# A change to a kernel

A Trainium2 kernel in raw Bass. Each change is traced through the code before it is run; then its result is given, and at the end why.

## The inputs

From the reference program:

~~~python
D_MODEL = 1024
BATCH = 1
SEQ = 512
DEPTH = 2
N_MIXERS = 2
N_GDN_LAYERS = (DEPTH + N_MIXERS - 1) // N_MIXERS
N_MLA_LAYERS = DEPTH // N_MIXERS
GDN_HEADS = 8
GDN_HEAD_DIM = 128
GDN_KEY_DIM = GDN_HEADS * GDN_HEAD_DIM
GDN_VALUE_DIM = GDN_HEADS * GDN_HEAD_DIM
GDN_CONV = 4
GDN_CHUNK = 64
GDN_IN = 2 * GDN_KEY_DIM + 2 * GDN_VALUE_DIM + 2 * GDN_HEADS
MLA_HEADS = 8
MLA_NOPE = 128
MLA_ROPE = 64
MLA_V = 128
MLA_Q_RANK = 384
MLA_KV_RANK = 256
MLA_IN = MLA_Q_RANK + MLA_KV_RANK + MLA_ROPE
ROPE_THETA = 10000.0
Q_BLOCK = 128
D_FF = ((8 * D_MODEL + 3 * 256 - 1) // (3 * 256)) * 256
N_MOD = 6
EPS = 1e-6
CHUNK = 64
MEM_LEN = 256
NEG_INF = -1e30
A_Q_HEADS = 8
A_KV_HEADS = 2
A_HEAD_DIM = 64
A_WINDOW = 128
A_WIN_CHUNKS = A_WINDOW // CHUNK
A_WIDTH = A_Q_HEADS * A_HEAD_DIM
B_HEADS = 4
B_KEY_DIM = 128
B_VAL_DIM = 128
B_WIDTH = B_HEADS * B_VAL_DIM
ROT_BASE = 10000.0
C_WIDTH = D_MODEL
C_CONV = 3
X_HEADS = 4
X_HEAD_DIM = D_MODEL // X_HEADS
ODD_IN = 4 * C_WIDTH
def setup_inputs(seed=0):
    out = dict(first_inputs(seed))
    for name, value in second_inputs(seed + 1).items():
        if name != "x":
            out[name + "_2"] = value
    return out
def setup_inputs(seed=0):
    import zlib
    import numpy as np
    out = dict(_drawn_inputs(seed))
    spreads = {}
    factors = {'gdn_norm_g': 3.212,
     'mla_q_norm_g': 8.0,
     'mla_kv_norm_g': 6.393,
     'e_norm_2': 5.453,
     'e_sink_2': 64.0,
     'o_norm_2': 17.451,
     'o_conv_b_2': 64.0,
     'c_norm_2': 8.0,
     'c_mem_norm_2': 8.0,
     'final_norm_2': 29.912}
    for name, (base, spread) in spreads.items():
        noise = np.random.default_rng([zlib.crc32(name.encode()), seed]).standard_normal(out[name].shape)
        drawn = base * np.exp(spread * noise) if base else spread * noise
        out[name] = __import__('jax').numpy.asarray(drawn.astype(out[name].dtype))
    for name, factor in factors.items():
        out[name] = (out[name] * factor).astype(out[name].dtype)
    return out
~~~

## The kernel

This version passes the check below. Parts that the changes do not touch are left out, as marked.

~~~python
from contextlib import ExitStack, contextmanager
import numpy as np
import concourse.bass as bass
from concourse import mybir
ALU = mybir.AluOpType
ACT = mybir.ActivationFunctionType
AX_X = mybir.AxisListType.X
F32 = mybir.dt.float32
F32R = mybir.dt.float32r
I32 = mybir.dt.int32
P = 128
T = 512
TT = T // P
D = 1024
KD = D // P
FF = 2816
FK = FF // P
HALF = FK // 2
MEM = 256
EPS = 1e-6
NEG = -1e30
SILU = "silu_and_others"
LN_EXP = "natural_log_exp_and_others"
CHUNK = 64
LEVELS = 6
TABLES = ["ident", "ones", "upto", "chunk_of", "decay_neg", "strict"] + \
         [f"level{n}" for n in range(LEVELS)] + ["causal_neg", "band_neg0", "band_neg1", "first_neg1"]
def tables():
    i = np.arange(P)
    row, col = i[:, None], i[None, :]
# ... lines 31 to 61 left out
    cols = np.stack([np.tile(inv_rope, 4),
                     np.tile(np.repeat(np.array([1.0, -1.0], f), 32), 2)], 1).astype(f)
    return square, wide, cols
VEC_A = [("ada_b0", 48), ("ada_b1", 48), ("c", 8), ("conv_w0", 8), ("conv_w1", 8), ("conv_w2", 8)]
VEC_B = [("mix0", 8), ("mix1", 8), ("ffn0", 8), ("ffn1", 8), ("gdn_norm", 1), ("q_norm", 3),
         ("kv_norm", 2), ("final", 8), ("e_norm", 8), ("o_norm", 8), ("cn0", 8), ("cn1", 8),
         ("cm0", 8), ("cm1", 8), ("final2", 8), ("conv_b", 8)]
PLAN = [("ab", 2), ("gdn", 32), ("gdn_out", 8)]
# ... lines 70 to 80 left out
NORM_OF = {"mix0": 0, "ffn0": 1, "mix1": 2, "ffn1": 3, "e": 4, "x0": 5, "o": 6, "x1": 7}
RUN_OF = {"mix0": 0, "ffn0": 1, "mix1": 2, "ffn1": 3, "e": 5, "x0": 6, "o": 7, "x1": 8}
UNIT0 = {"mla": 0, "e": 32, "x0": 64, "x1": 80}
PROB, PT = (8, 9), (10, 11)
VEC_LOADS = len(VEC_A) + len(VEC_B) + 4
VEC_ROWS = P + sum(n for _, n in VEC_B)
TWO_PI = 2 * np.pi
ADA_COLS = 256
ADA_HEAD = 8
ADA_LAYER = 6 * D // ADA_COLS
class Own:
    def __init__(self, eng, sem):
        self.eng, self.sem, self.base, self.off, self.n = eng, sem, 0, 0, 0
    def __call__(self, ins):
        ins.then_inc(self.sem, 1)
        self.n += 1
        return self.n
    def settle(self, n=None):
        self.eng.wait_ge(self.sem, self.off + self.base + (self.n if n is None else n))
    def now(self):
        return self.off + self.base + self.n
    @contextmanager
    def each(self, i, per, count):
        outer, self.base = self.base + self.n, self.base + self.n
        self.n, self.off = 0, i * per
        yield
        assert self.n == per, (self.n, per)
        self.base, self.off, self.n = outer + per * count, 0, 0
def build(nc, a, out):
    ctx = ExitStack()
    with ctx:
        def sb(name, shape, dt=F32):
            return ctx.enter_context(nc.sbuf_tensor(name, shape, dt))
        def sem(name):
            return ctx.enter_context(nc.semaphore(name))
        xT = sb("xT", [P, KD, T])
        hH, hL = sb("hH", [P, KD, T], F32R), sb("hL", [P, KD, T], F32R)
# ... lines 118 to 120 left out
        RA = sb("RA", [P, 24, T], F32R)
        yH, yL = RA[:, 0:8], RA[:, 8:16]
        uH, uL = RA[:, 0:HALF], RA[:, HALF:2 * HALF]
        memH = RA[:, 16:20].rearrange("p a (b t) -> p (a b) t", t=MEM)
        memL = RA[:, 20:24].rearrange("p a (b t) -> p (a b) t", t=MEM)
        WIDE = sb("WIDE", [P, 8, T])
        adaw = [WIDE[:, 4 * n:4 * n + 4].rearrange("p a (b t) -> p (a b) t", t=ADA_COLS) for n in range(2)]
        adaacc = sb("adaacc", [P, 2, ADA_COLS])
        A = sb("A", [P, 18, T])
        sq = sb("sq", [P, 2, T])
        tb = sb("tb", [P, 2, T])
        rstd = sb("rstd", [P, T])
        yt = sb("yt", [P, T])
        tab = sb("tab", [P, len(TABLES) * P])
        def table(name):
            n = TABLES.index(name)
            return tab[:, n * P:(n + 1) * P]
        ident, ones = table("ident"), table("ones")
        vec = sb("vec", [P, 2 * P])
        at, col = 0, {}
# ... lines 141 to 158 left out
        S = sb("S", [P, 2, P])
        mx, nm, esum, rinv = sb("mx", [P, 2]), sb("nm", [P, 2]), sb("esum", [P, 2]), sb("rinv", [P, 2])
        mss = sb("mss", [P, 4])
        chunk_decay = sb("chunk_decay", [P, 8])
        banks = [ctx.enter_context(nc.psum_tensor(f"bank{n}", [P, T], F32)) for n in range(8)]
        acc, SS, B3, B4, B5, B6, B7 = banks[:2], banks[2], *banks[3:]
        w_loaded = [sem(f"w_loaded{n}") for n in range(2)]
        w_begun = sem("w_begun")
        w_high = sem("w_high")
        w_split = sem("w_split")
        slab_done = sem("slab_done")
        taken = [sem(f"taken{n}") for n in range(2)]
        ada_loaded = [sem(f"ada_loaded{n}") for n in range(2)]
        ada_summed, ada_cols = sem("ada_summed"), sem("ada_cols")
        small_in, x_in, vec_in, wide_in, mem_in = (sem(n) for n in ("small_in", "x_in", "vec_in", "wide_in", "mem_in"))
        turned, turned_out = sem("turned"), sem("turned_out")
        act_own, dve_own, pe_own = sem("act_own"), sem("dve_own"), sem("pe_own")
        x_ready, sq_ready, ss_done = sem("x_ready"), sem("sq_ready"), sem("ss_done")
        rstd_ready, t_ready, hh_ready, h_ready = sem("rstd_ready"), sem("t_ready"), sem("hh_ready"), sem("h_ready")
        yt_ready, yh_ready, y_ready = sem("yt_ready"), sem("yh_ready"), sem("y_ready")
# ... lines 179 to 184 left out
        x_memt, x_memp, x_memhi, x_vp, x_vtok, x_pv = (sem(f"x_{n}") for n in ("memt", "memp", "memhi", "vp", "vtok", "pv"))
# ... lines 186 to 192 left out
        block = ctx.enter_context(nc.Block())
        def slab_view(t, kc, cols=P):
            return t[:, 0:kc * cols].rearrange("p (k c) -> p k c", k=kc)
        def by_cols(w, cols=P):
            return w.rearrange("(k p) (n c) -> n p k c", p=P, c=cols)
        @block.sync
        def _(sp):
            def load(s, slot, src, kc, cols=P):
                if not isinstance(s, int) or s >= 2:
                    sp.wait_ge(w_split, s - 1)
                sp.dma_start(slab_view(stage[slot], kc, cols), src).then_inc(w_loaded[slot], 16)
            def load_ada(n, slot, layer, at):
                if not isinstance(n, int) or n >= 2:
                    sp.wait_ge(ada_summed, n - 1)
                src = a["ada_w"][layer].rearrange("(k p) (n c) -> n p k c", p=P, c=ADA_COLS)
                sp.dma_start(adaw[slot], src[at]).then_inc(ada_loaded[slot], 16)
            def residual_loads(name, w, kc):
                v = by_cols(w)
                with sp.Fori(0, KD // 2) as i:
                    for j in range(2):
                        load(SLAB0[name] + i * 2 + j, j, v[i * 2 + j], kc)
# ... lines 214 to 219 left out
                    def turn(i, ada):
                        load(s0 + i * 2, 0, gate[i + HALF * half], KD)
                        load(s0 + i * 2 + 1, 1, up[i + HALF * half], KD)
                        if ada:
                            for j in range(2):
                                n = 12 * half + i * 2 + j
                                load_ada(ADA_LAYER + n, j, 1, n)
# ... lines 227 to 313 left out
        def _(pool):
            def split(s, half, slot, n):
                pool.wait_ge(w_loaded[slot], (half + 1) * 16)
                if not isinstance(s, int) or s >= 2:
                    pool.wait_ge(slab_done, s - 1)
                pool.sem_inc(w_begun, 1)
                pool.tensor_scalar(wH[slot][:, 0:n], stage[slot][:, 0:n], 1.0, 0.0, ALU.mult, ALU.add).then_inc(w_high, 1)
                pool.wait_ge(w_high, s + 1)
                pool.tensor_tensor(wL[slot][:, 0:n], stage[slot][:, 0:n], wH[slot][:, 0:n].bitcast(F32),
                                   ALU.subtract).then_inc(w_split, 1)
            for s in range(2):
                split(s, 0, s, 64)
# ... lines 326 to 331 left out
        @block.tensor
        def _(pe):
            pe.sem_inc(tr_ready, 2)
            pe.sem_inc(pv_done, 2)
            def free(b, uses):
                pe.wait_ge(taken[b], uses + 1)
            def product(bank, slot, xh, xl, kc=KD, n=T, cols=P, at=0, first=True, last=True):
                h, l = slab_view(wH[slot], kc, cols), slab_view(wL[slot], kc, cols)
                for k in range(kc):
                    c = slice(at, at + P)
                    pe.matmul(bank[:, 0:n], h[:, k, c], xh[:, k, :], start=first and k == 0, stop=False)
                    pe.matmul(bank[:, 0:n], h[:, k, c], xl[:, k, :], start=False, stop=False)
                    mm = pe.matmul(bank[:, 0:n], l[:, k, c], xh[:, k, :], start=False, stop=last and k == kc - 1)
                return mm
            def slab(s, slot, uses, xh, xl, kc=KD, n=T):
                pe.wait_ge(w_split, s + 1)
                free(slot, uses)
                product(acc[slot], slot, xh, xl, kc, n).then_inc(slab_done, 1)
            def turn_over(bank, tiles, width=P):
                for n, tile in enumerate(tiles):
                    mm = pe.transpose(bank[:, n * width:(n + 1) * width], tile, ident)
                return mm
            def ada_group(n, slot):
                pe.wait_ge(ada_summed, n + 1)
                for c in range(2):
                    mm = pe.matmul(SS[:, 2 * slot + c:2 * slot + c + 1], adaacc[:, slot, c * P:(c + 1) * P],
                                   ones[:, 0:1], start=True, stop=True)
                mm.then_inc(ada_cols, 1)
            def squares_first(r):
                pe.wait_ge(sq_ready, 9 * r + 1)
                pe.matmul(SS[:], ones, sq[:, 1, :], start=True, stop=False).then_inc(ss_done, 1)
            def squares(slot, count, last=False):
                pe.wait_ge(sq_ready, count)
                pe.matmul(SS[:], ones, sq[:, slot, :], start=False, stop=last).then_inc(ss_done, 1)
            def norm_squares(r):
                squares_first(r)
                squares(1, 9 * r + 1)
                for k in range(KD):
                    squares(k % 2, 9 * r + k + 2, k == KD - 1)
            def residual(name, xh, xl, kc, r=None):
                s0, u0 = SLAB0[name], USE0[name]
                if r is not None:
                    squares_first(r)
                with pe.Fori(0, KD // 2) as i:
                    for j in range(2):
                        slab(s0 + i * 2 + j, j, u0 // 2 + i, xh, xl, kc)
                        if r is not None:
                            squares((j + 1) % 2, 9 * r + i * 2 + j + 1)
                if r is not None:
                    squares(1, 9 * r + 9, True)
# ... lines 382 to 386 left out
                    def turn(i, ada):
                        for j in range(2):
                            slab(s0 + i * 2 + j, j, u0 // 2 + i, hH, hL)
                        if ada:
                            for j in range(2):
                                ada_group(ADA_LAYER + 12 * half + i * 2 + j, j)
# ... lines 393 to 511 left out
            def attend(base, units, score, widths, pv):
                for u in range(units + 2):
                    if u < units:
                        pe.wait_ge(exp_done, base + u + 1)
                        score(u, (B3, B4)[u % 2]).then_inc(sc_ready, 1)
                    if 1 <= u <= units:
                        w = u - 1
                        pe.wait_ge(pn_ready, base + w + 1)
                        pe.wait_ge(pt_ready, base + w + 1)
                        Pb = A[:, PROB[w % 2]]
                        turn_over((B5, B6)[w % 2], [Pb[:, t * P:(t + 1) * P] for t in range(widths[w])]).then_inc(tr_ready, 1)
                    if u >= 2:
                        w = u - 2
                        pe.wait_ge(pt_ready, base + w + 3)
                        pv(w)
# ... lines 527 to 558 left out
                def score(u, bank):
                    hh, t = u // TT, u % TT
                    c, n = slice(t * P, (t + 1) * P), (t + 1) * P
                    half = slice(64 * hh, 64 * hh + 64)
                    pe.matmul(bank[:, 0:n], qn[:, hh, c], kn[:, hh, 0:n], start=True, stop=False)
                    pe.matmul(bank[:, 0:n], qr[half, c], kr[half, 0:n], start=False, stop=False)
                    return pe.matmul(bank[:, t * P:n], ident, table("causal_neg"), start=False, stop=True)
                def pv(u):
                    hh, t = u // TT, u % TT
                    c = slice(t * P, (t + 1) * P)
                    if t == 0 and hh == 0:
                        pe.wait_ge(y_ready, i * 2 + 7)
                    for b in range(t + 1):
                        mm = pe.matmul((B7, SS)[hh][:, c], vt[:, b, hh * P:(hh + 1) * P], A[:, PT[u % 2], b * P:(b + 1) * P],
                                       start=b == 0, stop=b == t)
                    mm.then_inc(pv_done, 1)
# ... lines 575 to 589 left out
                def score(u, bank):
                    hh, t = u // TT, u % TT
                    half, c = slice(64 * hh, 64 * hh + 64), slice(t * P, (t + 1) * P)
                    if t == 0:
                        pe.matmul(bank[:, 0:P], A[half, 6, c], A[half, 13, c], start=True, stop=False)
                        return pe.matmul(bank[:, 0:P], ident, table("first_neg1"), start=False, stop=True)
                    pe.matmul(bank[:, 0:2 * P], A[half, 6, c], A[half, 13, (t - 1) * P:(t + 1) * P], start=True, stop=False)
                    n = TABLES.index("band_neg0")
                    return pe.matmul(bank[:, 0:2 * P], ident, tab[:, n * P:(n + 2) * P], start=False, stop=True)
                def pv(u):
                    hh, t = u // TT, u % TT
                    half, c = slice(64 * hh, 64 * hh + 64), slice(t * P, (t + 1) * P)
                    if u == 0:
                        pe.wait_ge(y_ready, 16 + i)
                    n = 1 if t == 0 else 2
                    for b in range(n):
                        mm = pe.matmul(B7[half, c], vg[:, t - n + 1 + b, :], A[:, PT[u % 2], b * P:(b + 1) * P],
                                       start=b == 0, stop=b == n - 1)
                    mm.then_inc(pv_done, 1)
                attend(UNIT0["e"] + i * 8, 8, score, [1, 2, 2, 2] * 2, pv)
            qT, kT, vT, vtk, gsl = A[:, 0], A[:, 1], A[:, 2], A[:, 3], A[:, 4]
            with pe.Fori(0, 4) as i:
                for j in range(4):
                    slab(SLAB0["e_b"] + i * 4 + j, j % 2, USE0["e_b"] // 2 + i * 2 + j // 2, hH, hL)
                free(0, USE0["e_b"] // 2 + i * 2 + 2)
                turn_over(B7, [vT[:, t * P:(t + 1) * P] for t in range(TT)]).then_inc(r_vt, 1)
                pe.wait_ge(r_qk, i * 2 + 2)
                pe.wait_ge(r_vtok, i + 1)
# ... lines 618 to 625 left out
                        w = t - 1
                        pe.wait_ge(r_scm, i * 4 + w + 1)
                        pe.matmul(B5[:, w * P:T], vtk[:, w * P:(w + 1) * P], A[:, 5 + w % 2, 0:(TT - w) * P],
                                  start=w == 0, stop=w == TT - 1).then_inc(r_pv, 1)
                pe.wait_ge(r_osq, i + 1)
                pe.matmul(B6[:], ones, sq[:, 0, :], start=True, stop=True).then_inc(r_oss, 1)
            pe.wait_ge(y_ready, 24)
            residual("e_out", yH, yL, KD, 6)
            def cross(r):
                base = UNIT0[f"x{r}"]
                pe.wait_ge(m["mem"], r + 1)
                mtok = A[:, 12:16].rearrange("p (t a) c -> p t (a c)", t=2)
                for k in range(KD):
                    if k >= 2:
                        pe.wait_ge(x_memt, r * 8 + k - 1)
                    turn_over((B5, B6)[k % 2], [mtok[:, t, k * P:(k + 1) * P] for t in range(2)]).then_inc(x_memp, 1)
                pe.wait_ge(h_ready, 8 * (NORM_OF[f"x{r}"] + 1))
                pe.wait_ge(x_memt, r * 8 + 8)
                qx, kx = A[:, 0:2], A[:, 2].rearrange("p (a b) -> p a b", a=2)
                vx, vtx = A[:, 3].rearrange("p (a b) -> p a b", a=2), A[:, 4].rearrange("p (a b) -> p a b", a=2)
                ptx = A[:, 5:7]
                with pe.Fori(0, 4) as i:
                    s0, u0 = SLAB0[f"x{r}"] + i * 6, USE0[f"x{r}"] // 2 + i * 3
                    for j in range(2):
                        slab(s0 + j, j, u0, hH, hL)
                    for j in range(2):
                        slab(s0 + 2 + j, j, u0 + 1, memH, memL, n=MEM)
                    for j in range(2):
                        slab(s0 + 4 + j, j, u0 + 2, memH, memL, n=MEM)
                    free(0, u0 + 3)
                    free(1, u0 + 3)
                    for t in range(2):
                        for c in range(2):
                            mm = pe.transpose(B7[:, t * MEM + c * P:t * MEM + (c + 1) * P], vtx[:, c, t * P:(t + 1) * P], ident)
                    mm.then_inc(x_vp, 1)
                    def score(u, bank):
                        for c in range(2):
                            mm = pe.matmul(bank[:, 0:MEM], qx[:, c, u * P:(u + 1) * P], kx[:, c, :], start=c == 0, stop=c == 1)
                        return mm
                    def pv(u):
                        if u < TT - 1:
                            return
                        pe.wait_ge(x_vtok, r * 4 + i + 1)
                        for c in range(2):
                            pe.wait_ge(y_ready, 24 + 16 * r + i * 2 + c - 1)
                            for b in range(2):
                                mm = pe.matmul((SS, B7)[c][:], vx[:, b, c * P:(c + 1) * P], ptx[:, b, :], start=b == 0, stop=b == 1)
                            mm.then_inc(x_pv, 1)
                    attend(base + i * TT, TT, score, [2] * TT, pv)
                pe.wait_ge(y_ready, 8 * (4 if r == 0 else 6))
                residual(f"x{r}_out", yH, yL, KD, 7 if r == 0 else 9)
            cross(0)
            pe.wait_ge(h_ready, 8 * (NORM_OF["o"] + 1))
            with pe.Fori(0, 8) as i:
                for j in range(4):
                    slab(SLAB0["o"] + i * 4 + j, j % 2, USE0["o"] // 2 + i * 2 + j // 2, hH, hL)
            pe.wait_ge(y_ready, 40)
            residual("o_out", yH, yL, KD, 8)
            cross(1)
            for k in range(KD):
                pe.wait_ge(f_norm, k + 1)
                if k >= 2:
                    pe.wait_ge(turned_out, k - 1)
                turn_over((B4, B5)[k % 2], [A[:, k, t * P:(t + 1) * P] for t in range(TT)]).then_inc(turned, 1)
        @block.scalar
        def _(act):
            own = Own(act, act_own)
            act.sem_inc(exp_done, 2)
            act.sem_inc(pt_ready, 2)
            def inv_sqrt(ready, count, out, in_, mean, times=1.0):
                act.preload_act_table_set(LN_EXP)
                act.wait_ge(ready, count)
                own(act.activation(out, in_, ACT.Ln, scale=mean, bias=EPS))
                own.settle()
                return act.activation(out, out, ACT.Exp, scale=-0.5, bias=float(np.log(times)))
            def square_x(k, slot, r, count):
                act.wait_ge(ss_done, 10 * r + count + 1)
                act.activation(sq[:, slot, :], xT[:, k, :], ACT.Square).then_inc(sq_ready, 1)
            def squares_of_x(r, before):
                for k in range(KD):
                    act.wait_ge(x_ready, before + k + 1)
                    square_x(k, k % 2, r, k)
            def rstd_of(r):
                inv_sqrt(ss_done, 10 * r + 10, rstd[:], SS[:], 1.0 / D).then_inc(rstd_ready, 1)
            def norm(which, shift):
                n = NORM_OF[which]
                rstd_of(RUN_OF[which])
                with act.Fori(0, KD // 2) as i:
                    for j in range(2):
                        act.wait_ge(t_ready, 8 * n + i * 2 + j + 1)
                        act.activation(hH[:, i * 2 + j, :], tb[:, j, :], ACT.Identity,
                                       bias=shift[:, bass.ds(i * 2 + j, 1)]).then_inc(hh_ready, 1)
            def residual(name, r):
                u0 = USE0[name] // 2
                with act.Fori(0, KD // 2) as i:
                    for j in range(2):
                        act.wait_ge(taken[j], u0 + i + 2)
                        square_x(i * 2 + j, j, r, i * 2 + j)
            def high_y(n, chunk, src=None):
                if src is None:
                    act.wait_ge(yt_ready, n - YT_SKIP[0] + 1)
                    src = yt[:]
                act.activation(yH[:, chunk, :], src, ACT.Copy).then_inc(yh_ready, 1)
            YT_SKIP = [0]
            def copy_sum(b, s, out, func=ACT.Copy, n=T, wait=slab_done):
                if func == ACT.Silu:
                    act.preload_act_table_set(SILU)
                act.wait_ge(wait, s + 1)
                act.activation(out, acc[b][:, 0:n], func).then_inc(taken[b], 1)
            def ffn(f, r):
                for half in range(2):
                    s0, u0 = SLAB0[f"f{f}{half}up"], USE0[f"f{f}{half}up"] // 2
                    with act.Fori(0, HALF) as i:
                        copy_sum(0, s0 + i * 2, A[:, 0], ACT.Silu)
                        act.wait_ge(taken[1], u0 + i + 2)
                        act.activation(uH[:, i, :], A[:, 1], ACT.Copy).then_inc(sil_ready, 1)
                residual(f"f{f}1down", r)
            act.wait_ge(vec_ready, 1)
            act.activation(cT[:], col["c"], ACT.Silu).then_inc(m["c"], 1)
            squares_of_x(0, 0)
            norm("mix0", modT[:, 0:8])
# ... lines 747 to 809 left out
            def attend(base, units, scale, widths, sink=None, pt=None):
                for u in range(units + 1):
                    if u < units:
                        n = widths[u] * P
                        if u == 0:
                            act.preload_act_table_set(LN_EXP)
                        act.wait_ge(nm_ready, base + u + 1)
                        act.wait_ge(tr_ready, base + u + 1)
                        ins = act.activation(A[:, PROB[u % 2], 0:n], (B3, B4)[u % 2][:, 0:n], ACT.Exp, scale=scale,
                                             bias=nm[:, u % 2:u % 2 + 1], accum_out=esum[:, u % 2:u % 2 + 1])
                        if sink is not None:
                            ins = act.activation(rinv[:, u % 2:u % 2 + 1], sink(u), ACT.Exp, bias=nm[:, u % 2:u % 2 + 1])
                        ins.then_inc(exp_done, 1)
                    if u >= 1:
                        w = u - 1
                        act.wait_ge(tr_ready, base + w + 3)
                        n = widths[w] * P
                        if pt is None:
                            act.wait_ge(pv_done, base + w + 1)
                            act.activation(A[:, PT[w % 2], 0:n], (B5, B6)[w % 2][:, 0:n], ACT.Copy).then_inc(pt_ready, 1)
                        else:
                            act.activation(pt(w), (B5, B6)[w % 2][:, 0:n].rearrange("p (b c) -> p b c", c=P),
                                           ACT.Copy).then_inc(pt_ready, 1)
# ... lines 833 to 854 left out
            act.wait_ge(m["kvt"], 1)
            act.activation(A[:, 2], B7[:], ACT.Copy).then_inc(m["vtok"], 1)
            act.wait_ge(taken[0], USE0["e_kv"] // 2 + 2)
            for grp in range(2):
# ... lines 859 to 863 left out
            with act.Fori(0, 4) as i:
                s = SLAB0["e_a"] + i * 2
                copy_sum(0, s, A[:, 6])
                copy_sum(1, s + 1, A[:, 7], ACT.Silu)
                act.activation(A[:, 13], A[:, 4 + i // 2], ACT.Copy)
                act.activation(A[:, 14, 0:TT * 64].rearrange("p (t c) -> p t c", c=64), vtk[:, i // 2], ACT.Copy).then_inc(m["g"], 1)
                attend(UNIT0["e"] + i * 8, 8, 64 ** -0.5, [1, 2, 2, 2] * 2,
                       sink=lambda u: bc8[:, 2, bass.ds(i * 2 + u // TT, 1)])
                high_y(16 + i, i)
            with act.Fori(0, 4) as i, own.each(i, 1, 4):
                s = SLAB0["e_b"] + i * 4
                copy_sum(0, s + 2, A[:, 2])
                copy_sum(1, s + 3, A[:, 4], ACT.Silu)
                act.wait_ge(r_vt, i + 1)
                act.activation(A[:, 3], B7[:], ACT.Copy).then_inc(r_vtok, 1)
                act.wait_ge(r_pv, i * 4 + 4)
                act.activation(sq[:, 0, :], B5[:], ACT.Square).then_inc(r_osq, 1)
                inv_sqrt(r_oss, i + 1, tb[:, 1, :], B6[:], 1.0 / P).then_inc(r_ors, 1)
                high_y(20 + i, 4 + i)
            residual("e_out", 6)
            def cross(r, run):
                act.dma_start(A[:, 12:16].rearrange("p (t a) c -> p t (a c)", t=2),
                              a["mem_2"][0].rearrange("(t p) d -> p t d", p=P)).then_inc(mem_in, 16)
                norm(f"x{r}", zeros8)
                act.wait_ge(mem_in, 16 * (r + 1))
                mtok = A[:, 12:16].rearrange("p (t a) c -> p t (a c)", t=2)
                dump = A[:, 0:2].rearrange("p a c -> p (a c)")
                for t in range(2):
                    own(act.activation(dump, mtok[:, t], ACT.Square, accum_out=mss[:, t:t + 1]))
                    own.settle()
                own(inv_sqrt(act_own, own.now(), mss[:, 2:4], mss[:, 0:2], 1.0 / D))
                own.settle()
                for t in range(2):
                    ins = act.activation(mtok[:, t], mtok[:, t], ACT.Copy, scale=mss[:, 2 + t:3 + t])
                ins.then_inc(m["mem"], 1)
                for k in range(KD):
                    act.wait_ge(x_memp, r * 8 + k + 1)
                    act.activation(memH[:, k], (B5, B6)[k % 2][:, 0:MEM], ACT.Copy,
                                   scale=col[f"cm{r}"][:, k:k + 1]).then_inc(x_memhi, 1)
                with act.Fori(0, 4) as i:
                    s = SLAB0[f"x{r}"] + i * 6
                    for c in range(2):
                        copy_sum(c, s + c, A[:, c])
                    for c in range(2):
                        copy_sum(c, s + 2 + c, A[:, 2, c * MEM:(c + 1) * MEM], n=MEM)
                    attend(UNIT0[f"x{r}"] + i * TT, TT, MEM ** -0.5, [2] * TT,
                           pt=lambda u: A[:, 5:7, u * P:(u + 1) * P])
                    for c in range(2):
                        act.wait_ge(x_pv, r * 8 + i * 2 + c + 1)
                        high_y(0, i * 2 + c, (SS, B7)[c][:])
                residual(f"x{r}_out", run)
            cross(0, 7)
            norm("o", zeros8)
            YT_SKIP[0] = 16
            with act.Fori(0, 8) as i:
                s = SLAB0["o"] + i * 4
                copy_sum(0, s, A[:, 0])
                copy_sum(1, s + 1, A[:, 1])
                copy_sum(1, s + 3, A[:, 2], ACT.Silu)
                high_y(32 + i, i)
            residual("o_out", 8)
            cross(1, 9)
            rstd_of(9)
            otok = A[:, 8:16].rearrange("p (t a) c -> p t (a c)", t=TT)
            for k in range(KD):
                act.wait_ge(turned, 9 + k + 1)
                act.activation(otok[:, :, k * P:(k + 1) * P], (B4, B5)[k % 2][:].rearrange("p (t c) -> p t c", c=P),
                               ACT.Copy).then_inc(turned_out, 1)
            act.wait_ge(turned_out, KD)
            act.dma_start(out[0].rearrange("(t p) d -> p t d", p=P), otok).then_inc(out_done, 16)
            act.wait_ge(out_done, 16)
        @block.vector
        def _(dve):
# ... lines 937 to 939 left out
            def per_tile(col4):
                return col4.unsqueeze(2).broadcast_to((P, TT, P))
            def tiles(t):
                return t.rearrange("p (t c) -> p t c", c=P)
            def on_tiles(t):
                return t.unsqueeze(1).broadcast_to((P, TT, P))
            def ada_sum(n, half, slot):
                dve.wait_ge(ada_loaded[slot], (half + 1) * 16)
                for k in range(KD):
                    if k == 0:
# ... lines 950 to 956 left out
                    else:
                        ins.then_inc(ada_summed, 1)
            def ada_write(n, slot, groups):
                dve.wait_ge(ada_cols, groups)
                return dve.tensor_tensor(modT[:, bass.ds(n * 2, 2)], SS[:, 2 * slot:2 * slot + 2],
                                         vec[:, bass.ds(n * 2, 2)], ALU.add)
            def gain_of(n, gain, at):
                own.settle()
                own(dve.scalar_tensor_tensor(out=gainA[:, n], in0=modT[:, at:at + 8], scalar=1.0, in1=gain,
                                             op0=ALU.add, op1=ALU.mult))
            def norm(which, gain, shift):
                n = NORM_OF[which]
                own.settle()
                dve.wait_ge(rstd_ready, RUN_OF[which] + 1)
                with dve.Fori(0, KD // 2) as i:
                    for j in range(2):
                        k = i * 2 + j
                        dve.scalar_tensor_tensor(out=tb[:, j, :], in0=xT[:, k, :], scalar=gain[:, bass.ds(k, 1)], in1=rstd[:],
                                                 op0=ALU.mult, op1=ALU.mult).then_inc(t_ready, 1)
                    for j in range(2):
                        k = i * 2 + j
                        dve.wait_ge(hh_ready, 8 * n + i * 2 + j + 1)
                        dve.scalar_tensor_tensor(out=hL[:, k, :], in0=tb[:, j, :], scalar=shift[:, bass.ds(k, 1)],
                                                 in1=hH[:, k, :].bitcast(F32), op0=ALU.add, op1=ALU.subtract).then_inc(h_ready, 1)
                    dve.wait_ge(h_ready, 8 * n + i * 2 + 2)
            def zero_squares():
                dve.memset(sq[:, 1, :], 0.0).then_inc(sq_ready, 1)
            def residual(name, gate, squares=True):
                s0, u0 = SLAB0[name], USE0[name]
                if squares:
                    zero_squares()
                with dve.Fori(0, KD // 2) as i:
                    for j in range(2):
                        k = i * 2 + j
                        dve.wait_ge(slab_done, s0 + i * 2 + j + 1)
                        dve.scalar_tensor_tensor(out=xT[:, k, :], in0=acc[j][:], scalar=gate[:, bass.ds(k, 1)], in1=xT[:, k, :],
                                                 op0=ALU.mult, op1=ALU.add).then_inc(taken[j], 1)
            def low_y(n, chunk, src=None):
                dve.wait_ge(yh_ready, n + 1)
                dve.tensor_tensor(yL[:, chunk, :], yt[:] if src is None else src, yH[:, chunk, :].bitcast(F32),
                                  ALU.subtract).then_inc(y_ready, 1)
                dve.wait_ge(y_ready, n + 1)
            def ffn(f):
                for half in range(2):
# ... lines 1001 to 1171 left out
            def rotate(out, turned_part, bank, cos, sin, width, done):
                own(dve.tensor_tensor(out, bank[:], cos, ALU.mult))
                for p0 in range(0, P, width):
                    to = p0 + width if p0 // width % 2 == 0 else p0 - width
                    ins = dve.tensor_tensor(turned_part[to:to + width, :], bank[p0:p0 + width, :], sin[p0:p0 + width, :], ALU.mult)
                done(ins)
# ... lines 1178 to 1191 left out
            def attend(base, units, scale, widths, sink=None):
                for u in range(units + 1):
                    if u < units:
                        b = slice(u % 2, u % 2 + 1)
                        dve.wait_ge(sc_ready, base + u + 1)
                        own(dve.reduce_max(mx[:, b], (B3, B4)[u % 2][:, 0:widths[u] * P], AX_X))
                        own.settle()
                        if sink is not None:
                            own(dve.tensor_scalar(mx[:, b], mx[:, b], scale, sink(u), ALU.mult, ALU.max))
                            own.settle()
                        dve.tensor_scalar(nm[:, b], mx[:, b], -1.0 if sink is not None else -scale, None, ALU.mult)\
                           .then_inc(nm_ready, 1)
                    if u >= 1:
                        w = u - 1
                        b, n = slice(w % 2, w % 2 + 1), widths[w] * P
                        dve.wait_ge(exp_done, base + w + 3)
                        if sink is not None:
                            own(dve.tensor_tensor(esum[:, b], esum[:, b], rinv[:, b], ALU.add))
                            own.settle()
                        own(dve.reciprocal(rinv[:, b], esum[:, b]))
                        own.settle()
                        dve.tensor_scalar(A[:, PROB[w % 2], 0:n], A[:, PROB[w % 2], 0:n], rinv[:, b], None, ALU.mult)\
                           .then_inc(pn_ready, 1)
            with dve.Fori(0, 4) as i, own.each(i, 2 + 16, 4):
                dve.wait_ge(slab_done, SLAB0["mla"] + i * 2 + 1)
                rotate(yt[:], tb[:, 0, :], SS, WIDE[:, 0], WIDE[:, 1], 32, own)
                own.settle()
                dve.tensor_tensor(A[:, 2], yt[:], tb[:, 0, :], ALU.add).then_inc(m["q"], 1)
                base = UNIT0["mla"] + i * 8
                attend(base, 8, (128 + 64) ** -0.5, [1, 2, 3, 4] * 2)
# ... lines 1222 to 1233 left out
            with dve.Fori(0, 4) as i, own.each(i, 8 * 4, 4):
                base = UNIT0["e"] + i * 8
                attend(base, 8, 64 ** -0.5, [1, 2, 2, 2] * 2, sink=lambda u: bc8[:, 2, bass.ds(i * 2 + u // TT, 1)])
                dve.wait_ge(pv_done, base + 10)
                dve.tensor_tensor(yt[:], B7[:], A[:, 7], ALU.mult).then_inc(yt_ready, 1)
                low_y(16 + i, i)
            with dve.Fori(0, 4) as i, own.each(i, 3, 4):
                for j in range(2):
                    u = USE0["e_b"] // 2 + i * 2
                    dve.wait_ge(slab_done, SLAB0["e_b"] + i * 4 + j + 1)
                    rotate(A[:, j], tb[:, 0, :], acc[j], WIDE[:, 2], WIDE[:, 3], 64, lambda ins: ins.then_inc(taken[j], 1))
                    own.settle()
                    dve.wait_ge(taken[j], u + 2)
                    dve.tensor_tensor(A[:, j], A[:, j], tb[:, 0, :], ALU.add).then_inc(r_qk, 1)
                    dve.wait_ge(r_qk, i * 2 + j + 1)
                for t in range(TT):
                    n = (TT - t) * P
                    dve.wait_ge(r_sc, i * 4 + t + 1)
                    if t >= 2:
                        dve.wait_ge(r_pv, i * 4 + t - 1)
                    dve.tensor_tensor(A[:, 5 + t % 2, 0:n], (B3, B4)[t % 2][:, 0:n], WIDE[:, 4 + i, 0:n], ALU.mult).then_inc(r_scm, 1)
                dve.wait_ge(r_ors, i + 1)
                own(dve.tensor_tensor(A[:, 7], B5[:], tb[:, 1, :], ALU.mult))
                own.settle()
                dve.tensor_tensor(yt[:], A[:, 7], A[:, 4], ALU.mult).then_inc(yt_ready, 1)
                low_y(20 + i, 4 + i)
            residual("e_out", ones8)
            def cross(r):
                norm(f"x{r}", col[f"cn{r}"], zeros8)
                for k in range(KD):
                    dve.wait_ge(x_memhi, r * 8 + k + 1)
                    dve.scalar_tensor_tensor(out=memL[:, k], in0=(B5, B6)[k % 2][:, 0:MEM], scalar=col[f"cm{r}"][:, k:k + 1],
                                             in1=memH[:, k].bitcast(F32), op0=ALU.mult, op1=ALU.subtract).then_inc(x_memt, 1)
                with dve.Fori(0, 4) as i, own.each(i, 8, 4):
                    s = SLAB0[f"x{r}"] + i * 6
                    for c in range(2):
                        dve.wait_ge(slab_done, s + 5 + c)
                        dve.tensor_copy(A[:, 4, c * MEM:(c + 1) * MEM], acc[c][:, 0:MEM]).then_inc(taken[c], 1)
                    dve.wait_ge(x_vp, r * 4 + i + 1)
                    dve.tensor_copy(A[:, 3], B7[:]).then_inc(x_vtok, 1)
                    attend(UNIT0[f"x{r}"] + i * TT, TT, MEM ** -0.5, [2] * TT)
                    for c in range(2):
                        low_y(24 + 16 * r + i * 2 + c, i * 2 + c, (SS, B7)[c][:])
                residual(f"x{r}_out", ones8)
# ... lines 1278 to 1295 left out
                own.settle()
                dve.wait_ge(taken[1], u + 3)
                own(dve.tensor_tensor(A[:, 5], A[:, 4], A[:, 2], ALU.mult))
                own.settle()
                dve.tensor_copy(yt[:], A[:, 5]).then_inc(yt_ready, 1)
                low_y(32 + i, i)
            residual("o_out", ones8)
            cross(1)
            dve.wait_ge(rstd_ready, 10)
            for k in range(KD):
                dve.scalar_tensor_tensor(out=A[:, k], in0=xT[:, k, :], scalar=col["final2"][:, k:k + 1], in1=rstd[:],
                                         op0=ALU.mult, op1=ALU.mult).then_inc(f_norm, 1)
def pieces_of(x, bits=8, n=4):
    out = []
    for _ in range(n):
        scale = 2.0 ** (bits - 1 - np.floor(np.log2(x)))
        out.append(float(np.floor(x * scale) / scale))
        x -= out[-1]
    return out + [float(np.float32(x))]
INPUTS = [
# ... lines 1316 to 1321 left out
def laid_out(inputs):
    uq = np.asarray(inputs["mla_w_uq"]).reshape(384, 4, 2, 192)
    ukv = np.asarray(inputs["mla_w_ukv"]).reshape(256, 4, 2, 2, P)
    rope = np.asarray(inputs["mla_w_in"])[0][:, 5 * P:]
    return {
        "mla_w_rope": np.concatenate([rope, rope], 1),
        "mla_w_uq": np.concatenate([uq[..., :P].reshape(384, 4, 2 * P), uq[..., P:].reshape(384, 4, P)], 2).reshape(384, -1),
        "mla_w_ukv": np.ascontiguousarray(ukv.transpose(0, 1, 3, 2, 4)).reshape(256, -1),
    }
def kernel(**inputs):
# ... lines 1332 to 1334 left out
    square, wide, cols = tables()
# ... lines 1336 to 1338 left out
    a = {n: nc.dram_tensor(f"in_{n}", v.shape, mybir.dt.from_np(v.dtype), kind="ExternalInput").ap()
         for n, v in arrays.items()}
    out = nc.dram_tensor("out", (1, T, D), F32, kind="ExternalOutput").ap()
# ... lines 1342 to 1345 left out
~~~

## The check

Each version is built for the chip and then run in the instruction-level simulator with its race detector on. The run must end, and the outputs must be finite and agree with the reference within bounds. A version can fail by a data race, a semaphore race, a deadlock, NaN or inf, wrong values, a read of memory that it has not written, or a refusal by the build. The simulator fills memory that was never written with NaN and refuses most reads of bytes that still belong to an earlier tile. The race detector takes semaphore waits and drains, with what follows from them, as order. Queue order serves between TensorE's matmuls and transposes, except in the row-tile case below; on another engine it does not order a compute instruction's write after an earlier compute instruction's read, whatever the distance. It also counts as data races, when nothing orders them, two engines on one PSUM bank and 32-partition quadrant, reads included; two matmuls from different row tiles of one tiling mode into one bank and quadrant; and two Pool instructions in which different Q7 cores both read or both write the same 16 partitions, the cores being counted from each operand's start partition. A wait on an engine's compute instruction covers its earlier compute instructions. Most reads of SBUF or PSUM bytes last written under another tensor's name are refused, padding included.

## Change 1, to the kernel above

~~~diff
--- before.py
+++ after.py
@@ -129,7 +129,6 @@
         A = sb("A", [P, 18, T])
         sq = sb("sq", [P, 2, T])
         tb = sb("tb", [P, 2, T])
-        rstd = sb("rstd", [P, T])
         yt = sb("yt", [P, T])
         tab = sb("tab", [P, len(TABLES) * P])
         def table(name):
@@ -162,6 +161,7 @@
         chunk_decay = sb("chunk_decay", [P, 8])
         banks = [ctx.enter_context(nc.psum_tensor(f"bank{n}", [P, T], F32)) for n in range(8)]
         acc, SS, B3, B4, B5, B6, B7 = banks[:2], banks[2], *banks[3:]
+        rstd, tn = B6, (B4, B5)
         w_loaded = [sem(f"w_loaded{n}") for n in range(2)]
         w_begun = sem("w_begun")
         w_high = sem("w_high")
@@ -335,10 +335,12 @@
             pe.sem_inc(pv_done, 2)
             def free(b, uses):
                 pe.wait_ge(taken[b], uses + 1)
-            def product(bank, slot, xh, xl, kc=KD, n=T, cols=P, at=0, first=True, last=True):
+            def product(bank, slot, xh, xl, kc=KD, n=T, cols=P, at=0, first=True, last=True, ready=None):
                 h, l = slab_view(wH[slot], kc, cols), slab_view(wL[slot], kc, cols)
                 for k in range(kc):
                     c = slice(at, at + P)
+                    if ready is not None:
+                        pe.wait_ge(h_ready, ready + k + 1)
                     pe.matmul(bank[:, 0:n], h[:, k, c], xh[:, k, :], start=first and k == 0, stop=False)
                     pe.matmul(bank[:, 0:n], h[:, k, c], xl[:, k, :], start=False, stop=False)
                     mm = pe.matmul(bank[:, 0:n], l[:, k, c], xh[:, k, :], start=False, stop=last and k == kc - 1)
@@ -629,16 +631,20 @@
                                   start=w == 0, stop=w == TT - 1).then_inc(r_pv, 1)
                 pe.wait_ge(r_osq, i + 1)
                 pe.matmul(B6[:], ones, sq[:, 0, :], start=True, stop=True).then_inc(r_oss, 1)
-            pe.wait_ge(y_ready, 24)
-            residual("e_out", yH, yL, KD, 6)
+            def memory(r):
+                mtok = A[:, 8:12].rearrange("p (t a) c -> p t (a c)", t=2)
+                pe.wait_ge(m["mem"], r + 1)
+                for n in range(4):
+                    if n >= 2:
+                        pe.wait_ge(x_memt, r * 8 + 2 * n - 2)
+                    for k in range(2):
+                        for t in range(2):
+                            f = 2 * n + k
+                            mm = pe.transpose((B3, B7)[n % 2][:, k * MEM + t * P:k * MEM + (t + 1) * P],
+                                              mtok[:, t, f * P:(f + 1) * P], ident)
+                    mm.then_inc(x_memp, 1)
             def cross(r):
                 base = UNIT0[f"x{r}"]
-                pe.wait_ge(m["mem"], r + 1)
-                mtok = A[:, 12:16].rearrange("p (t a) c -> p t (a c)", t=2)
-                for k in range(KD):
-                    if k >= 2:
-                        pe.wait_ge(x_memt, r * 8 + k - 1)
-                    turn_over((B5, B6)[k % 2], [mtok[:, t, k * P:(k + 1) * P] for t in range(2)]).then_inc(x_memp, 1)
                 pe.wait_ge(h_ready, 8 * (NORM_OF[f"x{r}"] + 1))
                 pe.wait_ge(x_memt, r * 8 + 8)
                 qx, kx = A[:, 0:2], A[:, 2].rearrange("p (a b) -> p a b", a=2)
@@ -674,11 +680,15 @@
                     attend(base + i * TT, TT, score, [2] * TT, pv)
                 pe.wait_ge(y_ready, 8 * (4 if r == 0 else 6))
                 residual(f"x{r}_out", yH, yL, KD, 7 if r == 0 else 9)
+            memory(0)
+            pe.wait_ge(y_ready, 24)
+            residual("e_out", yH, yL, KD, 6)
             cross(0)
             pe.wait_ge(h_ready, 8 * (NORM_OF["o"] + 1))
             with pe.Fori(0, 8) as i:
                 for j in range(4):
                     slab(SLAB0["o"] + i * 4 + j, j % 2, USE0["o"] // 2 + i * 2 + j // 2, hH, hL)
+            memory(1)
             pe.wait_ge(y_ready, 40)
             residual("o_out", yH, yL, KD, 8)
             cross(1)
@@ -713,7 +723,7 @@
                 with act.Fori(0, KD // 2) as i:
                     for j in range(2):
                         act.wait_ge(t_ready, 8 * n + i * 2 + j + 1)
-                        act.activation(hH[:, i * 2 + j, :], tb[:, j, :], ACT.Identity,
+                        act.activation(hH[:, i * 2 + j, :], tn[j][:], ACT.Identity,
                                        bias=shift[:, bass.ds(i * 2 + j, 1)]).then_inc(hh_ready, 1)
             def residual(name, r):
                 u0 = USE0[name] // 2
@@ -870,6 +880,27 @@
                 attend(UNIT0["e"] + i * 8, 8, 64 ** -0.5, [1, 2, 2, 2] * 2,
                        sink=lambda u: bc8[:, 2, bass.ds(i * 2 + u // TT, 1)])
                 high_y(16 + i, i)
+            def memory_rows(r):
+                mtok = A[:, 8:12].rearrange("p (t a) c -> p t (a c)", t=2)
+                dump = A[:, 12:14].rearrange("p a c -> p (a c)")
+                act.dma_start(mtok, a["mem_2"][0].rearrange("(t p) d -> p t d", p=P)).then_inc(mem_in, 16)
+                act.wait_ge(mem_in, 16 * (r + 1))
+                for t in range(2):
+                    own(act.activation(dump, mtok[:, t], ACT.Square, accum_out=mss[:, t:t + 1]))
+                    own.settle()
+                own(inv_sqrt(act_own, own.now(), mss[:, 2:4], mss[:, 0:2], 1.0 / D))
+                own.settle()
+                for t in range(2):
+                    ins = act.activation(mtok[:, t], mtok[:, t], ACT.Copy, scale=mss[:, 2 + t:3 + t])
+                ins.then_inc(m["mem"], 1)
+            def memory_high(r):
+                for n in range(4):
+                    act.wait_ge(x_memp, r * 4 + n + 1)
+                    for k in range(2):
+                        f = 2 * n + k
+                        act.activation(memH[:, f], (B3, B7)[n % 2][:, k * MEM:(k + 1) * MEM], ACT.Copy,
+                                       scale=col[f"cm{r}"][:, f:f + 1]).then_inc(x_memhi, 1)
+            memory_rows(0)
             with act.Fori(0, 4) as i, own.each(i, 1, 4):
                 s = SLAB0["e_b"] + i * 4
                 copy_sum(0, s + 2, A[:, 2])
@@ -880,26 +911,10 @@
                 act.activation(sq[:, 0, :], B5[:], ACT.Square).then_inc(r_osq, 1)
                 inv_sqrt(r_oss, i + 1, tb[:, 1, :], B6[:], 1.0 / P).then_inc(r_ors, 1)
                 high_y(20 + i, 4 + i)
+            memory_high(0)
             residual("e_out", 6)
             def cross(r, run):
-                act.dma_start(A[:, 12:16].rearrange("p (t a) c -> p t (a c)", t=2),
-                              a["mem_2"][0].rearrange("(t p) d -> p t d", p=P)).then_inc(mem_in, 16)
                 norm(f"x{r}", zeros8)
-                act.wait_ge(mem_in, 16 * (r + 1))
-                mtok = A[:, 12:16].rearrange("p (t a) c -> p t (a c)", t=2)
-                dump = A[:, 0:2].rearrange("p a c -> p (a c)")
-                for t in range(2):
-                    own(act.activation(dump, mtok[:, t], ACT.Square, accum_out=mss[:, t:t + 1]))
-                    own.settle()
-                own(inv_sqrt(act_own, own.now(), mss[:, 2:4], mss[:, 0:2], 1.0 / D))
-                own.settle()
-                for t in range(2):
-                    ins = act.activation(mtok[:, t], mtok[:, t], ACT.Copy, scale=mss[:, 2 + t:3 + t])
-                ins.then_inc(m["mem"], 1)
-                for k in range(KD):
-                    act.wait_ge(x_memp, r * 8 + k + 1)
-                    act.activation(memH[:, k], (B5, B6)[k % 2][:, 0:MEM], ACT.Copy,
-                                   scale=col[f"cm{r}"][:, k:k + 1]).then_inc(x_memhi, 1)
                 with act.Fori(0, 4) as i:
                     s = SLAB0[f"x{r}"] + i * 6
                     for c in range(2):
@@ -915,12 +930,14 @@
             cross(0, 7)
             norm("o", zeros8)
             YT_SKIP[0] = 16
+            memory_rows(1)
             with act.Fori(0, 8) as i:
                 s = SLAB0["o"] + i * 4
                 copy_sum(0, s, A[:, 0])
                 copy_sum(1, s + 1, A[:, 1])
                 copy_sum(1, s + 3, A[:, 2], ACT.Silu)
                 high_y(32 + i, i)
+            memory_high(1)
             residual("o_out", 8)
             cross(1, 9)
             rstd_of(9)
@@ -971,12 +988,12 @@
                 with dve.Fori(0, KD // 2) as i:
                     for j in range(2):
                         k = i * 2 + j
-                        dve.scalar_tensor_tensor(out=tb[:, j, :], in0=xT[:, k, :], scalar=gain[:, bass.ds(k, 1)], in1=rstd[:],
+                        dve.scalar_tensor_tensor(out=tn[j][:], in0=xT[:, k, :], scalar=gain[:, bass.ds(k, 1)], in1=rstd[:],
                                                  op0=ALU.mult, op1=ALU.mult).then_inc(t_ready, 1)
                     for j in range(2):
                         k = i * 2 + j
                         dve.wait_ge(hh_ready, 8 * n + i * 2 + j + 1)
-                        dve.scalar_tensor_tensor(out=hL[:, k, :], in0=tb[:, j, :], scalar=shift[:, bass.ds(k, 1)],
+                        dve.scalar_tensor_tensor(out=hL[:, k, :], in0=tn[j][:], scalar=shift[:, bass.ds(k, 1)],
                                                  in1=hH[:, k, :].bitcast(F32), op0=ALU.add, op1=ALU.subtract).then_inc(h_ready, 1)
                     dve.wait_ge(h_ready, 8 * n + i * 2 + 2)
             def zero_squares():
@@ -1237,6 +1254,14 @@
                 dve.wait_ge(pv_done, base + 10)
                 dve.tensor_tensor(yt[:], B7[:], A[:, 7], ALU.mult).then_inc(yt_ready, 1)
                 low_y(16 + i, i)
+            def memory_low(r):
+                for n in range(4):
+                    dve.wait_ge(x_memhi, r * 8 + 2 * n + 2)
+                    for k in range(2):
+                        f = 2 * n + k
+                        dve.scalar_tensor_tensor(out=memL[:, f], in0=(B3, B7)[n % 2][:, k * MEM:(k + 1) * MEM],
+                                                 scalar=col[f"cm{r}"][:, f:f + 1], in1=memH[:, f].bitcast(F32),
+                                                 op0=ALU.mult, op1=ALU.subtract).then_inc(x_memt, 1)
             with dve.Fori(0, 4) as i, own.each(i, 3, 4):
                 for j in range(2):
                     u = USE0["e_b"] // 2 + i * 2
@@ -1257,13 +1282,10 @@
                 own.settle()
                 dve.tensor_tensor(yt[:], A[:, 7], A[:, 4], ALU.mult).then_inc(yt_ready, 1)
                 low_y(20 + i, 4 + i)
+            memory_low(0)
             residual("e_out", ones8)
             def cross(r):
                 norm(f"x{r}", col[f"cn{r}"], zeros8)
-                for k in range(KD):
-                    dve.wait_ge(x_memhi, r * 8 + k + 1)
-                    dve.scalar_tensor_tensor(out=memL[:, k], in0=(B5, B6)[k % 2][:, 0:MEM], scalar=col[f"cm{r}"][:, k:k + 1],
-                                             in1=memH[:, k].bitcast(F32), op0=ALU.mult, op1=ALU.subtract).then_inc(x_memt, 1)
                 with dve.Fori(0, 4) as i, own.each(i, 8, 4):
                     s = SLAB0[f"x{r}"] + i * 6
                     for c in range(2):
@@ -1299,6 +1321,7 @@
                 own.settle()
                 dve.tensor_copy(yt[:], A[:, 5]).then_inc(yt_ready, 1)
                 low_y(32 + i, i)
+            memory_low(1)
             residual("o_out", ones8)
             cross(1)
             dve.wait_ge(rstd_ready, 10)
~~~

### Trace

1. Hunks in order.
 - `rstd` loses its SBUF buffer; `rstd, tn = B6, (B4, B5)`.
 - `product` gains `ready=None` with a wait on `h_ready`.
 - PE: the memory transposes leave `cross` for `memory(r)`, which uses B3/B7, `A[:, 8:12]`, `x_memp` (4 per r) and `x_memt`. It is called before the `e_out` and `o_out` residuals.
 - ACT `norm` reads `tn[j]`. `memory_rows` (DMA, `mem_in`, `mss`, dump `A[:, 12:14]`, `m["mem"]`) and `memory_high` (`x_memhi`) replace the block in `cross`.
 - DVE `norm` writes and reads `tn[j]`. `memory_low` (`x_memt`) replaces the block in `cross`.

2. `ready`: does any caller pass it? `slab` calls `product(acc[slot], slot, xh, xl, kc, n)` without it, and no hunk adds an argument, so the branch is dead.

3. Operand rules for PSUM `rstd` and `tn`.
 - The first DVE instruction has `in0=xT` (SBUF) and `in1=rstd[:]` (PSUM); the second has `in0=tn[j][:]` (PSUM) and `in1=hH` (SBUF). The Trainium skill's PSUM page allows one PSUM tensor input per Vector instruction and 4-byte writes; both hold.
 - ACT reads SS and writes B6 by Ln, settles, then runs Exp in place on fp32. The final `A[:, k]` product has one PSUM input, B6.
 - Other uses of `rstd` in left-out lines are not visible.

4. Bank traffic inside `norm`, n=5 (x0), base 40.
 - Trip 0: DVE reads B6, writes B4 (`t_ready` 41), then writes B5 (42). ACT reads B4 after 41. DVE is then in B5 and B6, a different bank.
 - DVE reads B4 only after `hh_ready` 41, when ACT has left B4 for B5. It reads B5 after 42.
 - Trip 1 rewrites B4 after `dve.wait_ge(h_ready, 8 * n + i * 2 + 2)` = 42, so its own reads are complete; ACT's are complete by `hh_ready` 42. The middle trip i=2 and last trip i=3 repeat this with 46 and 48.
 - ACT and DVE never share a bank here: ACT is finished with B6 before `rstd_ready`.

5. Entering a norm: is B6 free when ACT writes it? For x0, the last users are `pe.matmul(B6[:], ones, sq...)` and ACT's `inv_sqrt(r_oss, ...)`.
 - ACT waits `ss_done` 10*6+10 = 70. PE's increment follows its B6 matmul and its waits on `sq_ready`, which ACT raised after its own B6 reads, so ACT's write-after-read is covered by semaphores.
 - DVE writes B4 and B5 after `rstd_ready`. ACT reached that through `taken` in `residual`, raised by DVE after its `r_scm` reads of B4 and its read of B5. PE's writes there precede its `ss_done`.
 - For o (n=6, run 7), the attend reads of B3 to B6 by ACT and DVE precede the residual's `taken` and `sq_ready`. Same conclusion.

6. Leaving a norm: can PE write B4 to B6 too early? `cross` has `pe.wait_ge(h_ready, 8 * (NORM_OF[f"x{r}"] + 1))` = 48 (r=0), 64 (r=1), which follows all DVE reads of `tn` and `rstd`. The old transposes into B5/B6, which stood before that wait, are gone. At the end PE writes B4/B5 after `f_norm` while DVE reads B6. The corresponding PE waits of earlier phases are partly left out and are not guessed at.

7. `memory(0)`: are B3 and B7 free?
 - B3's last reader is DVE's `r_scm` multiply; PE waited `pe.wait_ge(r_scm, i * 4 + w + 1)` up to 16 for i=3.
 - B7's last reader is ACT's `r_vtok` copy; PE waited `r_vtok` 4. B7 is otherwise untouched in that loop.
 - `memory(1)`: `cross(0)` ended with PE's `y_ready` 32, after DVE's B7 read; B3's readers lie earlier on those same engines. Closed.

8. Counts, r=0.
 - PE: n=0 (B3, f 0,1), `x_memp` 1; n=1 (B7), 2; n=2 waits `x_memt` 2, meaning f 0,1 consumed; n=3 waits 4.
 - ACT waits 1, 2, 3, 4 and raises `x_memhi` to 8. DVE waits 2, 4, 6, 8, so ACT has read both halves of a bank before DVE enters it. While DVE is in B3, ACT is in B7.
 - ACT re-enters B3 after `x_memp` 3, which follows `x_memt` 2.
 - r=1: ACT waits 5 to 8, DVE 10 to 16, PE 10 and 12. `cross` waits 8 and 16. Consistent.
 - Shape: `B3[:, k*256 + t*128]` holds feature f, tokens t; the 256 columns match `memH[:, f]`.

9. `A[:, 8:12]` is PROB and PT. Does the DMA in `memory_rows(0)` hit a live tile? The preceding `high_y(19, 3)` waits `yt_ready` 12. DVE raised it after `pv_done` base+10, i.e. all eight `pv` of the last trip plus the initial 2. Every PE read of PT is done, and the PROB transposes earlier. The dump over A13 likewise follows all scores. `e_b` uses A0 to A7 in the printed lines.
 - The rows are then complete: `mem_in` 16, two Squares settled one by one, Ln and Exp settled, scaled copies, `m["mem"]`. PE waits on that.
 - r=1: `mem_in` 32. The old contents were consumed in `memory(0)` and `cross(0)`, before ACT passed norm("o"). `o` uses low A slices in the printed lines; part of its DVE loop is left out.
 - In `cross`, ACT's Exp overwrites A8/A9 after `x_memp`, the PE reads.

10. `memH`/`memL` written earlier: `RA[:, 16:24]`. `yH` and `yL` cover 0 to 15, so `e_out` and `o_out` operands are untouched. For r=1 the old readers are `cross(0)` slabs; ACT and DVE passed their `slab_done`. ffn's `uL` reads are older still.

11. `own` counts: `memory_rows` issues four `own` calls outside any `each`, so `off` is 0; `e_b`'s `each(i, 1, 4)` starts from the advanced base and still makes one call per trip (Ln). `own.now()` is evaluated after both Squares. Agreed.

12. Cycles? PE in `memory(0)` waits DVE's `memory_low`, which follows `low_y(23)`, which needs ACT's `high_y(23)`; that needs DVE's `yt_ready`, whose last need of PE is `r_oss` 4, issued by PE before `memory(0)`. In `o`, ACT stalls on the DMA before taking sums; PE waits through `free` and then goes on. `memory(1)` needs the o loops of ACT and DVE, fed by slabs PE has issued. No cycle.

13. Removed waits: `cross` on DVE lost its `x_memhi` waits, but `memory_low` performed them earlier; ACT's first `A[:, c]` write follows `slab_done`, whose chain covers older readers. Nothing else leaned on the removed block.

14. Weighing: no printed line gives a fault. The riskiest new access is DVE's `tn[j]` in B4/B5 beside ACT and PE, closed by `hh_ready`, the `h_ready` wait and PE's full `h_ready` wait. Remaining doubt lies in left-out users of `rstd`, B4 to B6 and A8 to A13. The forecast is a pass.

Verdict before the run: it passes the check (chance of passing: 80 in 100).

### Result

The version passed the check.

## Why change 1 passed

A near version failed with a data race:

~~~text
RaceCondition: Single-core race (core 0)
WRITE(A) without proper synchronization with prior op WRITE(A) which is DVE instruction #1533, but this WRITE is only synchronized with DVE instructions through #1531.
Prior Instruction I-8584 : DVE TensorTensor wait:S[slab_done]>=R[DVE_tmp_8581] out=[dt.float32@A_set:[[9216, 128], [1, 512]]] in=[dt.float32@bank0_set:[[512, 128], [1, 512]], dt.float32@WIDE_set+1024:[[4096, 128], [1, 512]]] op=AluOpType.mult  update:S[dve_own]++1
[cut]
~~~

From that version to this one:

~~~diff
--- before.py
+++ after.py
@@ -883,5 +883,5 @@
             def memory_rows(r):
                 mtok = A[:, 8:12].rearrange("p (t a) c -> p t (a c)", t=2)
-                dump = A[:, 0:2].rearrange("p a c -> p (a c)")
+                dump = A[:, 12:14].rearrange("p a c -> p (a c)")
                 act.dma_start(mtok, a["mem_2"][0].rearrange("(t p) d -> p t d", p=P)).then_inc(mem_in, 16)
                 act.wait_ge(mem_in, 16 * (r + 1))
~~~

The easiest place to break was the scratch tile of the Square pass that moved from `cross` to `memory_rows`. On ACT's queue `memory_rows(0)` stands before the `e_b` loop, and DVE may already be in that loop: its first trip waits only `slab_done` and then runs `rotate(A[:, j], ...)`, whose first instruction writes `A[:, 0]`. Nothing holds DVE back until ACT's dump is done.

The line that keeps it right is `dump = A[:, 12:14].rearrange("p a c -> p (a c)")`. In the printed lines, tiles 12 and 13 are not written by DVE in `e_b` or `o`. Before `memory_rows(0)`, the last printed use of `A[:, 13]` is as a score operand in the `e_a` loop, and ACT passed that through `high_y(19, 3)`, which waits for `yt_ready`, raised after `pv_done`.

The near version has `dump = A[:, 0:2]...`. Its message names a DVE TensorTensor multiply of `bank0` by `WIDE_set+1024` into `A_set` at offset 0, waiting on `slab_done` and incrementing `dve_own`. That is `rotate`'s first multiply with j=0, `acc[0]` and `WIDE[:, 2]`. The other write is cut from the message; the dump is the only line that differs between the two versions, so it is ACT's Square into the dump. The rule, that two engines' writes to the same bytes need semaphore waits or drains, or what follows from them, between them, comes from the message and the check.

On a chip. No chip run of this version is shown, and a pass in the simulator leaves that open.

The trace in hindsight. The forecast was right. Step 9 decided it: "The dump over A13 likewise follows all scores" with "`e_b` uses A0 to A7 in the printed lines" places the dump outside DVE's concurrent writes. It did not mark this as the riskiest access; step 14 chose `tn[j]`.

Step 13 holds: `memory_low` makes the `x_memhi` waits that DVE's `cross` lost, and ACT's first `A[:, c]` write in `cross` follows `slab_done`. Step 8 recounts: `x_memp` 1 to 4 and 5 to 8, `x_memhi` 8 and 16, `x_memt` 2 and 4, then 10 and 12, all agree. 

Steps 3, 6 and 9 rested partly on left-out lines (other `rstd` users, earlier PE waits, `o`'s DVE loop); the pass settles those doubts for the simulator only.

To carry over. When a block moves ahead of a loop on one engine's queue, check its scratch tile as well as its data against what the other engines write in that loop, since they may already be running it.
